# A change to a kernel

A Trainium2 kernel in raw Bass. Each change is traced through the code before it is run; then its result is given, and at the end why.

## The inputs

From the reference program:

~~~python
D_MODEL = 1024
BATCH = 1
SEQ = 512
DEPTH = 2
DEC_BATCH = 8
DEC_SEQ = 1
PAST_LEN = 1024
PAGE_SIZE = 128
N_HEADS = 16
QK_NOPE = 64
QK_ROPE = 32
V_HEAD = 64
Q_LORA = 384
KV_LORA = 256
ROPE_THETA = 10000.0
ATTN_SCALE = (QK_NOPE + QK_ROPE) ** -0.5
Q_BLOCK = 128
POOL_WINDOWS = (2, 4, 8, 16)
N_POOL_GROUPS = len(POOL_WINDOWS)
POOL_GROUP_WIDTH = D_MODEL // N_POOL_GROUPS
POOL_CTX = max(POOL_WINDOWS) - 1
N_EXPERTS = 16
N_EXPERT_GROUPS = 4
EXPERTS_PER_GROUP = N_EXPERTS // N_EXPERT_GROUPS
TOP_K = 2
D_EXPERT = 512
N_MIXERS = 2
N_MLA_LAYERS = (DEPTH + 1) // 2
N_POOL_LAYERS = DEPTH // 2
ALPHA = (2 * DEPTH) ** 0.25
BETA = (8 * DEPTH) ** -0.25
LN_EPS = 1e-5
RMS_EPS = 1e-6
kernel_name = 'mla_pool_hybrid_shared_router_moe_deepnorm_step'
~~~

The reference program's inputs, by name, type and shape:

~~~text
x_prompt: float32 [1, 512, 1024]
x_sample: float32 [8, 1, 1024]
cache_ckv: float32 [1, 80, 128, 256]
cache_krope: float32 [1, 80, 128, 32]
state_pool: float32 [1, 8, 15, 1024]
page_table: int32 [8, 8]
w_dq: float32 [1, 1024, 384]
g_q: float32 [1, 384]
w_uq: float32 [1, 384, 1536]
w_dkv: float32 [1, 1024, 288]
g_kv: float32 [1, 256]
w_uk: float32 [1, 256, 16, 64]
w_uv: float32 [1, 256, 16, 64]
w_o: float32 [1, 1024, 1024]
w_pool: float32 [1, 4, 256, 256]
pool_scale: float32 [1, 1024]
w_router: float32 [1024, 16]
router_bias: float32 [16]
w_gate: float32 [2, 16, 1024, 512]
w_up: float32 [2, 16, 1024, 512]
w_down: float32 [2, 16, 512, 1024]
ln1_g: float32 [2, 1024]
ln1_b: float32 [2, 1024]
ln2_g: float32 [2, 1024]
ln2_b: float32 [2, 1024]
~~~

## The kernel

This version passes the check below. Parts that the changes do not touch are left out, as marked.

~~~python
from contextlib import ExitStack
import numpy as np
import concourse.bass as bass
from concourse import mybir
D = 1024
SEQ = 512
DB = 8
TOK = SEQ + DB
P = 128
NT = SEQ // P + 1
KD = D // P
H, NOPE, ROPE, VH = 16, 64, 32, 64
PAIRS = H // 2
QL, KVL = 384, 256
MQ, MKV = QL // P, KVL // P
HQ = NOPE + ROPE
PAGE, NPAGES, NPHYS = 128, 8, 80
PAST = PAGE * NPAGES
E, GROUPS, EPG, F = 16, 4, 4, 512
KF = F // P
CTX = 15
WINDOWS = (2, 4, 8, 16)
ALPHA = 4.0 ** 0.25
SCALE = HQ ** -0.5
LN_EPS, RMS_EPS = 1e-5, 1e-6
BIG = 1e30
HALF = TOK // 2
CAP = 96
KOV = (TOK - 1) // CAP
NOV = 10
TILES = E + NOV
BAND = P + CTX
F32 = mybir.dt.float32
I32 = mybir.dt.int32
ALU = mybir.AluOpType
ACT = mybir.ActivationFunctionType
AXX = mybir.AxisListType.X
def rows_of(i):
    return P if i < NT - 1 else DB
def constants():
    parts, place, at = [], {}, 0
    def put(name, a, *dims):
        nonlocal at
        full = np.zeros((P, int(np.prod(a.shape[1:]))), np.float32)
        full[:a.shape[0]] = a.reshape(a.shape[0], -1)
        parts.append(full)
        place[name] = (at, dims or a.shape[1:])
        at += full.shape[1]
    def rowwise(v):
        return np.broadcast_to(np.asarray(v, np.float32).reshape(1, -1), (P, np.size(v)))
# ... lines 51 to 62 left out
    def natural(t):
        out = np.zeros((P, NT, half), np.float32)
        for j in range(NT):
            out[:rows_of(j), j] = t[P * j:P * j + rows_of(j)]
        return out
# ... lines 68 to 71 left out
    band = np.zeros((P, 2, 4, BAND), np.float32)
# ... lines 73 to 103 left out
def build(nc, t, consts_shape, place):
    ctx = ExitStack()
    with ctx:
        def sem(name):
            return ctx.enter_context(nc.semaphore(name))
        def sb(name, shape, dt=F32):
            return ctx.enter_context(nc.sbuf_tensor(name, shape, dt))
        ring = [sb("ring0", [P, 12288]), sb("ring1", [P, 12288])]
        X = sb("X", [P, NT, D])
        gb = sb("gb", [P, 4, D])
        C = sb("C", list(consts_shape))
        wr = sb("wr", [P, KD, E])
# ... lines 116 to 118 left out
        PS = ctx.enter_context(nc.psum_tensor("PS", [P, 4096], F32))
        def view(buf, off, *dims):
            n = int(np.prod(dims))
            ap = buf[:, off:off + n]
            if len(dims) == 2:
                return ap.rearrange("p (a b) -> p a b", a=dims[0])
            if len(dims) == 3:
                return ap.rearrange("p (a b c) -> p a b c", a=dims[0], b=dims[1])
            return ap
        def const(name):
            off, dims = place[name]
            if len(dims) == 3:
                n = int(np.prod(dims))
                return C[:, off:off + n].rearrange("p (a b c) -> p a b c", a=dims[0], b=dims[1])
            return view(C, off, *dims)
        def bank(b, *dims, off=0):
            return view(PS, 512 * b + off, *(dims or (512,)))
        ident, ones, before = const("ident"), const("ones"), const("before")
        rope_q, cos_k, sin_k = const("rope_q"), const("cos_k"), const("sin_k")
        causal, own_sample = const("causal"), const("own_sample")
        band, band_s, own_s = const("band"), const("band_s"), const("own_s")
        slot0, slot_over, steps = const("slot0"), const("slot_over"), const("steps")
        before_e, earlier, prefer = const("before_e"), const("earlier"), const("prefer")
        no_row = const("no_row")
        real_row, over_k, even_k, expert = (const(n) for n in ("real_row", "over_k", "even_k", "expert"))
        ln_eps, rms_eps = const("ln_eps"), const("rms_eps")
        wg = [view(r, 0, KD, F) for r in ring]
        wu = [view(r, 4096, KD, F) for r in ring]
        wd = [view(r, 8192, KF, D) for r in ring]
        R0, R1 = ring
        wo = view(R0, 0, KD, D)
        V = view(R0, 8192, 4, D)
        kraw = view(R0, 8192, NT, ROPE)
        krot = view(R0, 8192 + 160, NT, ROPE)
        gkv = view(R0, 8192 + 320, KVL)
        rtmp = view(R0, 8192 + 576, 4, 80)
        rq = view(R0, 8192 + 900, TOK)
        sqj = view(R0, 8192 + 1420, KVL)
        kdup = view(R0, 8192 + 1680, NT, 4, ROPE)
        wdq = view(R1, 0, KD, QL)
        wdkv = view(R1, 3072, KD, KVL + ROPE)
        sq = view(R1, 5376, MQ, TOK)
        prob = view(R1, 0, 4, 512)
        probT = view(R1, 2048, 2, 512)
# ... lines 163 to 175 left out
        XT = view(arena, 7168, KD, TOK)
        xr = [[view(R0, 8192 + 1024 * s, KD, P) for s in range(2)], [view(arena, 7168 + 1024 * s, KD, P) for s in range(2)]]
        wukT = view(arena, 7168, PAIRS, KVL)
        qlat = view(arena, 9216, MKV, DB, H)
        olat = view(arena, 9472, MKV, DB, H)
        ps_s = view(arena, 9728, PAST + DB)
        psT_s = view(arena, 10760, NPAGES + 1, H)
        wuv = view(arena, 11328, MKV, D)
        cq = view(arena, 13376, MQ, TOK)
        qs = view(arena, 7000, PAIRS, 16)
        qr = view(arena, 14936, DB, H)
        xe = [view(arena, 768 * s, CAP // 32, D // 4) for s in range(2)]
        xeT = [view(arena, 2048 + 768 * s, KD, CAP) for s in range(2)]
# ... lines 189 to 197 left out
        RT = 11328
        def rt(n, *dims):
            nonlocal RT
            v = view(arena, RT, *(dims or (n,)))
            RT += n
            return v
# ... lines 204 to 232 left out
        ZSTEP = -(-(TILES + 2) // (PAIRS - 2))
        xs = nc.dram_tensor("expert_rows", (ZSTEP * (PAIRS - 2) * CAP, D), F32).ap()
        yd = nc.dram_tensor("expert_out", (TILES * CAP, D), F32).ap()
# ... lines 236 to 256 left out
        wq_even, wq_odd, q_ps, q_ev, for_act, act_ev = (
            sem(n) for n in ("wq_even", "wq_odd", "q_ps", "q_ev", "for_act", "act_ev"))
# ... lines 259 to 277 left out
        def expert_sems(L):
            two = ("wg_ld", "wu_ld", "wd_ld", "xe_ld", "y_st", "gate_ps", "up_ps", "down_ps")
            one = ("xeT_set", "sg_set", "h_set", "y_set")
            return {n: [sem(f"{n}{s}_{L}") for s in range(2)] for n in two} | {n: sem(f"{n}_{L}") for n in one}
        S = [expert_sems(0), expert_sems(1)]
        block = ctx.enter_context(nc.Block())
        def bcast(row, n=P):
            return row.unsqueeze(0).to_broadcast([n] + list(row.shape))
        turn_bank = [4, 5, 7]
        page_bank = [4, 5, 3]
        def score(i):
            return bank((2, 2, 1, 0)[i], P * (i + 1), off=256 if i == 0 else 0)
        def scored(i):
            return min(4 - i, 4) if i > 1 else 4
        def hold(eng, s, value):
            eng.wait_ge(s, value)
            if not isinstance(value, int):
                eng.sem_inc(passed, 1)
        @block.sync
        def _(sp):
# ... lines 298 to 308 left out
            def load_pair(j):
                sp.dma_start(wqn, t["w_uq"][0].rearrange("(m p) n -> p m n", p=P)[:, :, bass.ds(2 * HQ * j, 2 * HQ)]
                             ).then_inc(wqn_ld, 16)
                sp.dma_start(wuk, t["w_uk"][0].rearrange("(m p) h d -> p m (h d)", p=P)[:, :, bass.ds(P * j, P)]
                             ).then_inc(wuk_ld, 16)
            load_pair(0)
            sp.dma_start(wuv, t["w_uv"][0].rearrange("(m p) h d -> p m (h d)", p=P)).then_inc(wuv_ld, 16)
            sp.dma_start(wr[:, :, :], t["w_router"].rearrange("(k p) n -> p k n", p=P)).then_inc(router_ld, 16)
            sp.dma_start(bias_row, bcast(t["router_bias"])).then_inc(router_ld, 16)
            sp.dma_start(gb[:, 0, :], bcast(t["ln1_g"][0])).then_inc(gb_ld[0][0], 16)
# ... lines 319 to 328 left out
            sp.dma_start(t["o_kr_s"][0, :, 0, :], krot[0:DB, 4, :]).then_inc(latent_st, 16)
            sp.dma_start(t["o_pool_s"][0, :, 0:CTX - 1, :], t["state_pool"][0, :, 1:CTX, :]).then_inc(out_st, 16)
            sp.wait_ge(wq_odd, 1)
            sp.wait_ge(for_act, 3)
            load_pair(1)
            def load_pages(b, s):
                for n in range(NPAGES):
                    page = sp.value_load(page_ids[0:1, bass.ds(b * NPAGES + n, 1)], min_val=0, max_val=NPHYS - 1)
                    sp.dma_start(ckp[s][:, n, :], t["cache_ckv"][0, bass.ds(page, 1), :, :].rearrange("a p d -> (a p) d")
                                 ).then_inc(page_ld[s], 16)
# ... lines 339 to 343 left out
            with sp.Fori(2, PAIRS) as j:
# ... lines 345 to 347 left out
                sp.dma_start(xs[bass.ds(ZSTEP * CAP * (j - 2), ZSTEP * CAP), :].rearrange("(a p) d -> p a d", p=CAP),
                             zeros.to_broadcast([CAP, ZSTEP, D])).then_inc(zero_st, 16)
            sp.dma_start(yd[E * CAP:, :].rearrange("(a p) d -> p a d", p=CAP), zeros.to_broadcast([CAP, NOV, D])
                         ).then_inc(zero_st, 16)
# ... lines 352 to 356 left out
            load_pages(DB - 1, 1)
            def load_expert(L, e, s, gate_free=None, up_free=None, down_free=None):
                q = S[L]
                if gate_free:
# ... lines 361 to 371 left out
            for L in range(2):
# ... lines 373 to 376 left out
                else:
# ... lines 378 to 380 left out
                    sp.dma_start(pscale, bcast(t["pool_scale"][0])).then_inc(st_ld, 16)
                    sp.dma_start(state[0:DB * CTX, :], t["state_pool"][0].rearrange("b c d -> (b c) d")).then_inc(st_ld, 16)
                    sp.wait_ge(ln_out[0], 2 * NT)
                    sp.dma_start(t["o_pool_p"][0, 0, :, :], X[P - CTX:P, 3, :]).then_inc(pool_out, 16)
                    sp.dma_start(t["o_pool_s"][0, :, CTX - 1, :], X[0:DB, 4, :]).then_inc(pool_out, 16)
                    load_expert(1, 1, 0, (S[0]["gate_ps"][1], nh), (S[0]["up_ps"][1], 2 * nh), (S[0]["down_ps"][1], nh))
                sp.wait_ge(tab_set, 2 * L + 2)
# ... lines 388 to 400 left out
        def _(pe):
            turns = [0]
            def turn():
                n = turns[0]
                turns[0] += 1
                if n >= 3:
                    pe.wait_ge(turn_ev, n - 2)
                return turn_bank[n % 3]
            def transpose_x(i, g, b):
                n = rows_of(i)
                for kk in range(4):
                    last = nc.tensor.transpose(bank(b, 4, P)[:, kk, 0:n], X[0:n, i, P * (4 * g + kk):P * (4 * g + kk + 1)],
                                               ident[0:n, 0:n])
                return last
            for i in range(NT):
                pe.wait_ge(x_ld[i], 16 if i else 32)
                for g in range(2):
                    n = 2 * i + g
# ... lines 419 to 433 left out
            def sum_squares():
                pe.wait_ge(c_ld, 16)
                pe.wait_ge(cq_squared, 2 * MQ)
                pe.wait_ge(cq_copied, 2 * MQ)
                for hf in range(2):
                    for m in range(MQ):
                        last = nc.tensor.matmul(bank(hf, HALF), ones, sq[:, m, HALF * hf:HALF * (hf + 1)],
                                                start=(m == 0), stop=(m == MQ - 1))
                    last.then_inc(cq_sum, 1)
# ... lines 443 to 465 left out
            def project_q(parity, hf, b):
                for m in range(MQ):
                    last = nc.tensor.matmul(bank(b, HALF), wuq[:, m, P * parity:P * (parity + 1)],
                                            cq[:, m, HALF * hf:HALF * (hf + 1)], start=(m == 0), stop=(m == MQ - 1))
                last.then_inc(q_ps, 1)
            def q_even(j, first):
                pe.wait_ge(wq_even, j + 1)
                if not first:
                    pe.wait_ge(act_ev, 3 if isinstance(j, int) and j == 1 else 4 * j - 2)
                project_q(0, 0, 4)
                if not first:
                    pe.wait_ge(act_ev, 4 * j - 1)
                project_q(0, 1, 7)
            def v_both(j):
                pe.wait_ge(q_ev, 4 * j + 1)
                for i in range(4):
                    for c in range(MKV):
                        last = nc.tensor.matmul(bank(4, 4, P)[:, i, :], ckT[:, c, P * i:P * (i + 1)],
                                                wuv[:, c, bass.ds(P * j, P)], start=(c == 0), stop=(c == MKV - 1))
                last.then_inc(for_act, 1)
            def q_odd(j, first):
                pe.wait_ge(wq_odd, j + 1)
                pe.wait_ge(q_ev, 4 * j + 2)
                project_q(1, 0, 7)
                pe.wait_ge(act_ev, 1 if first else 4 * j)
                project_q(1, 1, 4)
            def k_both(j):
                pe.wait_ge(q_ev, 4 * j + 3)
                pe.wait_ge(wuk_ld, 16 * (j + 1))
                for c in range(MKV):
                    last = nc.tensor.matmul(bank(7), wuk[:, c, :], ckT[:, c, 0:SEQ], start=(c == 0), stop=(c == MKV - 1))
                last.then_inc(for_act, 1)
                pe.wait_ge(q_ev, 4 * j + 4)
                for c in range(MKV):
                    last = nc.tensor.transpose(bank(4, MKV, P)[:, c, :], wuk[:, c, :], ident)
                last.then_inc(for_act, 1)
            def scores(par):
                for i in (3, 2, 1, 0):
                    nc.tensor.matmul(score(i), qT[par][:, P * i:P * (i + 1)], kT[par][:, 0:P * (i + 1)],
                                     start=True, stop=True).then_inc(s_ps, 1)
            def attend(p, par, meanwhile):
                def turned(i):
                    hold(pe, exp_set, 8 * p + 4 * par + 4 - i)
                    for k in range(i + 1):
                        last = nc.tensor.transpose(bank(5 + i % 2, 4, P)[:, k, :], prob[:, i, P * k:P * (k + 1)], ident)
                    last.then_inc(t_ps, 1)
                def weighed(i):
                    hold(pe, pt_ev[i % 2], 4 * p + 2 * par + (3 - i) // 2 + 1)
                    for k in range(i + 1):
                        last = nc.tensor.matmul(bank(3, 4, VH, off=256 * par)[:, i, :], probT[:, i % 2, P * k:P * (k + 1)],
                                                V[:, k, bass.ds(P * p + VH * par, VH)], start=(k == 0), stop=(k == i))
                    return last
                turned(3)
                turned(2)
                if meanwhile:
                    meanwhile(p + 1)
                if par:
                    pe.wait_ge(o_ev, 2 * p + 1)
                weighed(3)
                turned(1)
                weighed(2)
                turned(0)
                weighed(1)
                weighed(0).then_inc(o_ps, 1)
            def turn_heads(p):
                pe.wait_ge(o_ev, 2 * p + 2)
                for i in range(4):
                    last = nc.tensor.transpose(bank(7, 4, P)[:, i, :], osb[:, i, :], ident)
                last.then_inc(for_act, 1)
            def pair(p, after_one, more):
                pe.wait_ge(q_ev, 4 * p + 4)
                pe.wait_ge(act_ev, 4 * p + 2)
                scores(0)
                if after_one:
                    turn_heads(p - 1)
                if more:
                    q_even(p + 1, False)
                attend(p, 0, v_both if more else None)
                scores(1)
                if more:
                    q_odd(p + 1, False)
                attend(p, 1, k_both if more else None)
            pe.wait_ge(cq_done, 1)
            pe.wait_ge(ck_ev, NT)
            pe.wait_ge(wuv_ld, 16)
            q_even(0, True)
            v_both(0)
            q_odd(0, True)
            k_both(0)
            pe.wait_ge(q_ev, 4)
            pe.wait_ge(kr_ready, 3)
            pair(0, False, True)
            with pe.Fori(1, PAIRS - 1) as p:
                pair(p, True, True)
            pair(PAIRS - 1, True, False)
            turn_heads(PAIRS - 1)
            def latent_q():
                pe.wait_ge(ln_z[0], 4)
                for j in range(PAIRS):
                    for c in range(MKV):
                        last = nc.tensor.matmul(bank(3, MKV, PAIRS, 16)[:, c, j, :], wukT[:, j, P * c:P * (c + 1)], qs[:, j, :],
                                                start=True, stop=True)
                last.then_inc(ql_ps, 1)
            def turn_pages(b, s, use):
                pe.wait_ge(page_ld[s], 16 * NPAGES * use)
                n = 0
                for c in range(3):
                    if c == MKV:
                        pe.wait_ge(kr_dup, b + 1)
                    for hf in range(2):
                        if n >= 3:
                            pe.wait_ge(tp_ev[(n - 3) % 2], 3 * b + (n - 3) // 2 + 1)
                        elif n == 2 and isinstance(b, int) and b == 0:
                            pe.wait_ge(qb_set, 1)
                        for a in range(4):
                            pg = 4 * hf + a
                            src = (ckp[s][:, pg, P * c:P * (c + 1)] if c < MKV
                                   else krp[s][:, pg, :, :].rearrange("p a b -> p (a b)"))
                            last = nc.tensor.transpose(bank(page_bank[n % 3], 4, P)[:, a, :], src, ident)
                        last.then_inc(tp_ps, 1)
                        n += 1
            def turn_latent_out(b):
                hold(pe, onat_set, b + 1)
                for c in range(MKV):
                    last = nc.tensor.transpose(bank(7, MKV, H, off=256)[:, c, :], onat[0:H, P * c:P * (c + 1)], ident[0:H, 0:H])
                last.then_inc(ol_ps, 1)
            def sample(b, s, before, after_one, following):
                pe.wait_ge(tp_ev[0], 3 * b + 3)
                pe.wait_ge(tp_ev[1], 3 * b + 3)
# ... lines 595 to 615 left out
            def weigh_pages(b, s):
                pe.wait_ge(spT_ev, b + 1)
                for n in range(NPAGES):
                    nc.tensor.matmul(bank(7, KVL)[0:H, :], psT_s[:, n, :], ckp[s][:, n, :], start=(n == 0), stop=False)
                nc.tensor.matmul(bank(7, KVL)[0:H, :], psT_s[0:DB, NPAGES, :], ckv[0:DB, 4, :], start=False, stop=True
                                 ).then_inc(pv_ps, 1)
            def samples():
                sample(0, 0, None, False, (1, 1, 1))
                with pe.Fori(0, (DB - 2) // 3) as u:
                    for d in (1, 2, 3):
                        sample(3 * u + d, d % 3, (d - 1) % 3, True, (3 * u + d + 1, (d + 1) % 3, u + 1 + (d + 1) // 3))
                sample(DB - 1, 1, 0, True, None)
                weigh_pages(DB - 1, 1)
                turn_latent_out(DB - 1)
                pe.wait_ge(ol_ev, DB)
                for j in range(PAIRS):
                    for c in range(MKV):
                        last = nc.tensor.matmul(bank(3, PAIRS, DB, 2, off=256)[:, j, :, :], wuv[:, c, P * j:P * (j + 1)],
                                                olat[:, c, :, 2 * j:2 * j + 2], start=(c == 0), stop=(c == MKV - 1))
                last.then_inc(uv_ps, 1)
            def mix(L, i):
                n, b0 = rows_of(i), 2 * (i % 2)
                if i >= 2:
                    pe.wait_ge(ln_z[L], i - 1)
                if i == NT - 1:
                    for k in range(KD):
                        for g in range(4):
                            out = bank(0, 256)[32 * g:32 * g + n, :]
                            if L == 0:
                                last = nc.tensor.matmul(out, oT[:, k, SEQ:TOK], wo[:, k, 256 * g:256 * (g + 1)],
                                                        start=(k == 0), stop=(k == KD - 1))
                            elif k < 2:
                                last = nc.tensor.matmul(out, poolT[:, 2 * g + k, SEQ:TOK], wpool[:, 2 * g + k, :],
                                                        start=(k == 0), stop=(k == 1))
                elif L == 0:
                    for hf in range(2):
                        for k in range(KD):
                            last = nc.tensor.matmul(bank(b0 + hf)[0:n, :], oT[:, k, P * i:P * i + n],
                                                    wo[:, k, 512 * hf:512 * (hf + 1)], start=(k == 0), stop=(k == KD - 1))
                else:
                    for g in range(4):
                        for kk in range(2):
                            last = nc.tensor.matmul(view(PS, 512 * b0 + 256 * g, 256)[0:n, :],
                                                    poolT[:, 2 * g + kk, P * i:P * i + n], wpool[:, 2 * g + kk, :],
                                                    start=(kk == 0), stop=(kk == 1))
                last.then_inc(mix_ps, 1)
            def pool(i):
                pe.wait_ge(ln_out[0], NT + i + 1)
                if i < 4:
                    for g in range(2):
                        b = turn()
                        for c in range(4):
                            k = 4 * g + c
                            out = bank(b, 4, P)[:, c, :]
                            last = nc.tensor.matmul(out, X[:, i, P * k:P * (k + 1)], band[:, min(i, 1), k // 2, 0:P],
                                                    start=True, stop=(i == 0))
                            if i:
                                last = nc.tensor.matmul(out[:, 0:CTX], X[:, i - 1, P * k:P * (k + 1)], band[:, 1, k // 2, P:BAND],
                                                        start=False, stop=True)
                        last.then_inc(turn_ps, 1)
                else:
                    b = turn()
                    pe.wait_ge(st_ld, 32)
                    for k in range(KD):
                        out = bank(b, KD, DB)[:, k, :]
                        nc.tensor.matmul(out, state[0:DB * CTX, P * k:P * (k + 1)], band_s[0:DB * CTX, k // 2, :],
                                         start=True, stop=False)
                        last = nc.tensor.matmul(out, X[0:DB, 4, P * k:P * (k + 1)], own_s[0:DB, k // 2, :],
                                                start=False, stop=True)
                    last.then_inc(turn_ps, 1)
            def router(L, i):
                n = rows_of(i)
                pe.wait_ge(ln_out[L], i + 1)
                for g in range(2):
                    transpose_x(i, g, turn()).then_inc(turn_ps, 1)
                pe.wait_ge(turn_ev, turns[0])
                if i == 0:
                    pe.wait_ge(lg_zero, L + 1)
                for k in range(KD):
                    last = nc.tensor.matmul(bank(6, NT, E)[0:n, i, :], xr[L][i % 2][:, k, 0:n], wr[:, k, :],
                                            start=(k == 0), stop=(k == KD - 1))
                if i == NT - 1:
                    last.then_inc(lg_ps, 1)
            def counts(L):
                pe.wait_ge(sel_set, L + 1)
                nc.tensor.matmul(bank(6, NT * E, off=128), before, r_sel, start=True, stop=True)
                last = nc.tensor.matmul(bank(6, NT * E, off=208), ones, r_sel, start=True, stop=True)
                last.then_inc(cnt_ps, 1)
            def experts(L):
                q = S[L]
                def tile(u, s):
                    tl = 2 * u + s
                    w = 1 - s
                    pe.wait_ge(q["xeT_set"], tl + 1)
                    pe.wait_ge(q["wg_ld"][w], 16 * (u + 1))
                    for f in range(KF):
                        for k in range(KD):
                            last = nc.tensor.matmul(bank(s, KF, CAP)[:, f, :], wg[w][:, k, P * f:P * (f + 1)], xeT[s][:, k, :],
                                                    start=(k == 0), stop=(k == KD - 1))
                    last.then_inc(q["gate_ps"][s], 1)
                    pe.wait_ge(q["wu_ld"][w], 16 * (u + 1))
                    for f in range(KF):
                        out = bank(2 + s, KF, CAP)[:, f, :] if f < KF - 1 else bank(6 + s, CAP)
                        for k in range(KD):
                            last = nc.tensor.matmul(out, wu[w][:, k, P * f:P * (f + 1)], xeT[s][:, k, :],
                                                    start=(k == 0), stop=(k == KD - 1))
                        if f >= KF - 2:
                            last.then_inc(q["up_ps"][s], 1)
                    pe.wait_ge(q["h_set"], 2 * tl + 1)
                    pe.wait_ge(q["wd_ld"][w], 16 * (u + 1))
                    pe.wait_ge(q["y_set"], 2 * tl + 2)
                    for blocks in (range(KF - 1), (KF - 1,)):
                        if KF - 1 in blocks:
                            pe.wait_ge(q["h_set"], 2 * tl + 2)
                        for hf in range(2):
# ... lines 731 to 739 left out
            pe.wait_ge(wo_ld, 16)
            pe.wait_ge(act_ev, 4 * PAIRS)
            pe.sem_inc(pv_ps, 2)
            pe.wait_ge(router_ld, 32)
# ... lines 744 to 759 left out
            def pool_then(i):
                pool(i)
                pool_turns.append(turns[0])
            def mix_pooled(i):
                pe.wait_ge(turn_ev, pool_turns[i])
                if i == 0:
                    pe.wait_ge(wp_ready, 1)
                mix(1, i)
# ... lines 768 to 778 left out
        def _(pool_e):
            nc.gpsimd.memset(zero_src, 0.0).then_inc(zero_set, 1)
            def copy_even():
                nc.gpsimd.tensor_copy(wuq[:, :, 0:HQ], wqn[:, :, 0:HQ])
                nc.gpsimd.tensor_copy(wuq[:, :, 96:112], wqn[:, :, 80:96])
                nc.gpsimd.tensor_copy(wuq[:, :, 112:128], wqn[:, :, 64:80]).then_inc(wq_even, 1)
            def copy_odd():
                nc.gpsimd.tensor_copy(wuq[:, :, 128:160], wqn[:, :, 160:192])
                nc.gpsimd.tensor_copy(wuq[:, :, 160:176], wqn[:, :, 176:192])
                nc.gpsimd.tensor_copy(wuq[:, :, 176:192], wqn[:, :, 160:176])
                nc.gpsimd.tensor_copy(wuq[:, :, 192:256], wqn[:, :, 96:160]).then_inc(wq_odd, 1)
# ... lines 790 to 798 left out
            def load_keys(b, s):
                for n in range(NPAGES):
                    page = pool_e.value_load(page_ids[0:1, bass.ds(b * NPAGES + n, 1)], min_val=0, max_val=NPHYS - 1)
                    pool_e.dma_start(krp[s][:, n, 0, :], t["cache_krope"][0, bass.ds(page, 1), :, :].rearrange("a p d -> (a p) d")
                                     ).then_inc(kr_ld, 16)
                hold(pool_e, kr_ld, 16 * NPAGES * (b + 1))
                nc.gpsimd.tensor_copy(krp[s][:, :, 1:4, :], krp[s][:, :, 0:1, :].to_broadcast([P, NPAGES, 3, ROPE])
                                      ).then_inc(kr_dup, 1)
            def shift(L, i):
                n = rows_of(i)
                if i == 0:
                    hold(pool_e, gb_ld[L][1], 32)
                hold(pool_e, ln_gam[L], i + 1)
                nc.gpsimd.tensor_tensor(X[0:n, i, :], X[0:n, i, :], gb[0:n, 3, :], ALU.add).then_inc(ln_out[L], 1)
# ... lines 813 to 822 left out
            for L in range(2):
# ... lines 824 to 827 left out
                for i in range(NT):
                    for idx in (idx_a, idx_b):
                        pool_e.indirect_dma_start(
                            xs[:, :], bass.IndirectOffsetOnAxis(ap=idx[0:rows_of(i), i:i + 1], axis=0),
                            X[0:rows_of(i), i, :], None).then_inc(scat, 16)
                hold(pool_e, scat, 160 * (L + 1))
                if L == 0:
# ... lines 835 to 841 left out
                def gather(i):
                    n, s = rows_of(i), i % 3
                    if i >= 3:
                        hold(pool_e, ln_z[L], NT + i - 2)
                    for idx, y in ((idx_a, ya), (idx_b, yb)):
                        pool_e.indirect_dma_start(y[s][0:n, :], None, yd[:, :],
                                                  bass.IndirectOffsetOnAxis(ap=idx[0:n, i:i + 1], axis=0)).then_inc(gath[s], 16)
                for i in range(3):
                    gather(i)
# ... lines 851 to 861 left out
        def _(act):
            act.wait_ge(kraw_zero, 1)
            for i in range(NT):
                act.wait_ge(xt_ps, 2 * i + 2)
                nc.scalar.activation(XT[:, 4:8, P * i:P * i + rows_of(i)], bank((2 * i + 1) % 4, 4, P)[:, :, 0:rows_of(i)],
                                     ACT.Copy).then_inc(xt_ev[1], 1)
            for n in range(2 * MQ):
                act.wait_ge(cq_copied, n + 1)
# ... lines 870 to 881 left out
                if i == 0:
                    for hf in range(2):
                        act.wait_ge(cq_sum, hf + 1)
                        nc.scalar.activation(rq[:, HALF * hf:HALF * (hf + 1)], bank(hf, HALF), ACT.Sqrt, scale=1.0 / QL,
                                             bias=rms_eps).then_inc(rq_std, 1)
            for i in range(NT):
                n = rows_of(i)
                act.wait_ge(ck_ps, i + 1)
                nc.scalar.activation(ckT[:, :, P * i:P * i + n], bank(6 + i % 2, 3, P)[:, :, 0:n], ACT.Copy).then_inc(ck_ev, 1)
            def take_v(j, n):
                act.wait_ge(for_act, n)
                nc.scalar.activation(V[:, :, bass.ds(P * j, P)], bank(4, 4, P), ACT.Copy).then_inc(act_ev, 1)
            def take_k(j, n):
                act.wait_ge(for_act, n)
                nc.scalar.activation(kT[0][0:64, :], bank(7)[0:64, :], ACT.Copy)
                nc.scalar.activation(kT[1][64:128, :], bank(7)[64:128, :], ACT.Copy).then_inc(act_ev, 1)
                act.wait_ge(for_act, n + 1)
                nc.scalar.activation(wukT[:, bass.ds(j, 1), :], bank(4, 1, KVL), ACT.Copy).then_inc(act_ev, 1)
            def exps(p, par):
                for i in (3, 2, 1, 0):
                    act.wait_ge(min_set, 8 * p + 4 * par + scored(i))
                    c = 4 * par + i
                    nc.scalar.activation(prob[:, i, 0:P * (i + 1)], score(i), ACT.Exp, scale=-1.0,
                                         bias=mneg[:, c:c + 1], accum_out=rsum[:, c:c + 1]).then_inc(exp_set, 1)
            def take_probs(p, par, i):
                act.wait_ge(t_ps, 8 * p + 4 * par + 4 - i)
                nc.scalar.activation(probT[:, 1, 0:P * (i + 1)], bank(6, P * (i + 1)), ACT.Copy).then_inc(pt_ev[1], 1)
            def take_heads(p, n):
                act.wait_ge(for_act, n)
                nc.scalar.activation(oT[:, bass.ds(p, 1), 0:SEQ], bank(7, 1, SEQ), ACT.Copy).then_inc(act_ev, 1)
            def pair(p, after_one, more):
                if after_one:
                    take_heads(p - 1, 4 * p + 3)
                exps(p, 0)
                take_probs(p, 0, 3)
                if more:
                    take_v(p + 1, 4 * p + 4)
                take_probs(p, 0, 1)
                exps(p, 1)
                take_probs(p, 1, 3)
                if more:
                    take_k(p + 1, 4 * p + 5)
                take_probs(p, 1, 1)
            act.wait_ge(rq_std, 2)
            act.wait_ge(cq_done, 1)
            act.wait_ge(latent_st, 16 * 10)
            take_v(0, 1)
            take_k(0, 2)
            pair(0, False, True)
            with act.Fori(1, PAIRS - 1) as p:
                pair(p, True, True)
            pair(PAIRS - 1, True, False)
            take_heads(PAIRS - 1, 4 * PAIRS)
            turns = [0]
            def take_turn(dst, src_dims, cols=None):
                n = turns[0]
                turns[0] += 1
                act.wait_ge(turn_ps, n + 1)
                src = bank(turn_bank[n % 3], *src_dims)
                nc.scalar.activation(dst, src if cols is None else src[:, :, 0:cols], ACT.Copy).then_inc(turn_ev, 1)
            def deviation(L, which, i):
                n = rows_of(i)
                act.wait_ge(ln_agg[L], NT * which + i + 1)
                nc.scalar.activation(std[0:n, i:i + 1], mv[0:n, i, 1:2], ACT.Sqrt, bias=ln_eps[0:n, :]).then_inc(ln_std[L], 1)
            def normalise(L, i):
                n = rows_of(i)
                deviation(L, 1, i)
                act.wait_ge(ln_rstd[L], i + 1)
                nc.scalar.activation(X[0:n, i, :], X[0:n, i, :], ACT.Identity, scale=rstd[0:n, i:i + 1],
                                     bias=nmr[0:n, i:i + 1]).then_inc(ln_nrm[L], 1)
            def take_rows(L, i):
                for g in range(2):
                    take_turn(xr[L][i % 2][:, 4 * g:4 * g + 4, 0:rows_of(i)], (4, P), rows_of(i))
            def experts(L):
                q = S[L]
                def load_rows(s, first):
                    for c in range(4):
                        act.dma_start(xe[s][32 * c:32 * (c + 1), :, :],
                                         xs[first, 256 * c:256 * (c + 1)].rearrange("(a j) d -> j a d", j=32)
                                         ).then_inc(q["xe_ld"][s], 16)
# ... lines 962 to 969 left out
                for i in range(NT):
                    n = rows_of(i)
                    nc.scalar.activation(X[0:n, i, :], X[0:n, i, :], ACT.Copy, scale=ALPHA).then_inc(xscaled, 1)
                def tile(u, s, stored):
                    tl = 2 * u + s
                    act.wait_ge(q["xeT_set"], tl + 1)
                    load_rows(s, bass.ds(CAP * (tl + 2), CAP))
                    act.wait_ge(q["gate_ps"][s], u + 1)
                    nc.scalar.activation(sg[s], bank(s, KF, CAP), ACT.Silu).then_inc(q["sg_set"], 1)
                    act.wait_ge(q["down_ps"][s], u + 1)
                    if stored:
                        act.wait_ge(q["y_st"][s], 16 * u)
                    nc.scalar.activation(ys[s][0:CAP, 0:512], bank(4)[0:CAP, :], ACT.Copy).then_inc(q["y_set"], 1)
                    act.wait_ge(q["y_set"], 2 * tl + 4)
                    act.dma_start(yd[bass.ds(CAP * tl, CAP), :], ys[s][0:CAP, :]).then_inc(q["y_st"][s], 16)
                tile(0, 0, False)
                tile(0, 1, False)
# ... lines 987 to 989 left out
            def take_pages(b):
                for n in (1, 3, 5):
                    act.wait_ge(tp_ps, 6 * b + n + 1)
                    nc.scalar.activation(kpT[:, n // 2, 512:1024], bank(page_bank[n % 3]), ACT.Copy).then_inc(tp_ev[1], 1)
            def take_latent_out(b):
                act.wait_ge(ol_ps, b + 1)
                nc.scalar.activation(olat[:, :, bass.ds(b, 1), :], bank(7, MKV, 1, H, off=256), ACT.Copy).then_inc(ol_ev, 1)
            def sample(b, after_one, more):
                act.wait_ge(smin_set, b + 1)
                nc.scalar.activation(ps_s[0:H, :], view(PS, 0, PAST + DB)[0:H, :], ACT.Exp, scale=-1.0,
                                     bias=s_mneg[0:H, :], accum_out=s_sum[0:H, :]).then_inc(sexp_set, 1)
                if more:
                    take_pages(b + 1)
                if after_one:
                    take_latent_out(b - 1)
            def samples():
                sample(0, False, True)
                with act.Fori(1, DB - 1) as b:
                    sample(b, True, True)
                sample(DB - 1, True, False)
                take_latent_out(DB - 1)
            deviation(0, 0, 0)
            for i in range(1, 4):
                take_rows(0, i - 1)
                deviation(0, 0, i)
            act.wait_ge(zero_st, 16 * (PAIRS - 1))
            take_pages(0)
            take_rows(0, 3)
# ... lines 1018 to 1041 left out
        def _(dve):
            chain = [0]
            def link(ins):
                chain[0] += 1
                ins.then_inc(dve_step, 1)
                dve.wait_ge(dve_step, chain[0])
            def mark(ins):
                chain[0] += 1
                ins.then_inc(dve_step, 1)
                return chain[0]
            def after(count):
                dve.wait_ge(dve_step, count)
# ... lines 1054 to 1108 left out
            def mins(p, par):
                for i in (3, 2, 1, 0):
                    hold(dve, s_ps, 8 * p + 4 * par + scored(i))
                    w = P * (i + 1)
                    sc = score(i)
                    v.tensor_tensor_reduce(sc, sc, causal[:, SEQ - w:SEQ], 1.0, BIG, ALU.add, ALU.min,
                                           mneg[:, 4 * par + i:4 * par + i + 1]).then_inc(min_set, 1)
            def take_probs(p, par):
                for i in (2, 0):
                    dve.wait_ge(t_ps, 8 * p + 4 * par + 4 - i)
                    v.tensor_copy(probT[:, 0, 0:P * (i + 1)], bank(5, P * (i + 1))).then_inc(pt_ev[0], 1)
            def head_out(p, par):
                dve.wait_ge(exp_set, 8 * p + 4 * par + 4)
                v.reciprocal(rinv[:, 4 * par:4 * par + 4], rsum[:, 4 * par:4 * par + 4]).then_inc(rinv_set, 1)
                dve.wait_ge(rinv_set, 2 * p + par + 1)
                dve.wait_ge(o_ps, 2 * p + par + 1)
                v.tensor_tensor(osb[:, :, VH * par:VH * (par + 1)], bank(3, 4, VH, off=256 * par),
                                rinv[:, 4 * par:4 * par + 4].unsqueeze(2).to_broadcast([P, 4, VH]), ALU.mult).then_inc(o_ev, 1)
            def pair(p, more):
                for par in range(2):
                    mins(p, par)
                    if more:
                        take_q(p + 1, par, 0, 4 * p + 5 + 2 * par)
                        take_q(p + 1, par, 1, 4 * p + 6 + 2 * par)
                    take_probs(p, par)
                    head_out(p, par)
# ... lines 1135 to 1140 left out
            def set_qb(b, s):
                v.tensor_copy(qb[s][:, 0:MKV, :].unsqueeze(2), qlat[:, :, bass.ds(b, 1), :])
                v.tensor_copy(qb[s][:, MKV:MKV + 1, :], qr[:, bass.ds(b, 1), :]).then_inc(qb_set, 1)
            def take_pages(b):
                for n in (0, 2, 4):
                    dve.wait_ge(tp_ps, 6 * b + n + 1)
                    v.tensor_copy(kpT[:, n // 2, 0:512], bank(page_bank[n % 3])).then_inc(tp_ev[0], 1)
            def latent_out(b):
                dve.wait_ge(pv_ps, b + 3)
                v.tensor_scalar(onat[0:H, :], bank(7, KVL)[0:H, :], s_inv[0:H, :], None, ALU.mult).then_inc(onat_set, 1)
            def sample(b, after_one, more_in):
                if more_in is not None:
                    set_qb(b + 1, more_in)
# ... lines 1154 to 1217 left out
            def norm1(L, i):
                n = rows_of(i)
                x, gains, offsets = X[0:n, i, :], gb[0:n, 0, :], gb[0:n, 1, :]
                stats(L, 0, i)
                if i == 0:
                    dve.wait_ge(gb_ld[L][0], 32)
                dve.wait_ge(ln_agg[L], i + 1)
                link(v.scalar_tensor_tensor(out=x, in0=x, scalar=mv[0:n, i, 0:1], in1=gains, op0=ALU.subtract, op1=ALU.mult))
                dve.wait_ge(ln_std[L], i + 1)
                link(v.reciprocal(rstd[0:n, i:i + 1], std[0:n, i:i + 1]))
                v.scalar_tensor_tensor(out=x, in0=x, scalar=rstd[0:n, i:i + 1], in1=offsets, op0=ALU.mult, op1=ALU.add
                                       ).then_inc(ln_out[L], 1)
            def spread(L, i):
                n = rows_of(i)
                dve.wait_ge(ln_std[L], NT + i + 1)
                link(v.reciprocal(rstd[0:n, i:i + 1], std[0:n, i:i + 1]))
                v.tensor_scalar(nmr[0:n, i:i + 1], mv[0:n, i, 0:1], rstd[0:n, i:i + 1], -1.0, ALU.mult, ALU.mult).then_inc(ln_rstd[L], 1)
            def gain(L, i):
                n = rows_of(i)
                dve.wait_ge(ln_nrm[L], i + 1)
                if i == 0:
                    dve.wait_ge(gb_ld[L][1], 32)
                v.tensor_tensor(X[0:n, i, :], X[0:n, i, :], gb[0:n, 2, :], ALU.mult).then_inc(ln_gam[L], 1)
            def route(L):
                def five(a):
                    return a.rearrange("p (a b) -> p a b", a=NT)
                def by_group(a):
                    return a.rearrange("p (a b) -> p a b", b=EPG)
# ... lines 1246 to 1339 left out
                def turn_rows(s):
                    v.transpose(xeT[s].rearrange("p m (a j) -> p a m j", j=32).bitcast(mybir.dt.uint32),
                                xe[s].rearrange("p a (i m) -> p a m i", i=32).bitcast(mybir.dt.uint32)
                                ).then_inc(q["xeT_set"], 1)
# ... lines 1344 to 1400 left out
_INS = ["x_prompt", "x_sample", "cache_ckv", "cache_krope", "state_pool", "page_table", "w_dq", "g_q", "w_uq", "w_dkv",
        "g_kv", "w_uk", "w_uv", "w_o", "w_pool", "pool_scale", "w_router", "router_bias", "w_gate", "w_up", "w_down",
        "ln1_g", "ln1_b", "ln2_g", "ln2_b"]
_OUTS = [("o_y_p", (1, SEQ, D)), ("o_y_s", (DB, 1, D)), ("o_ckv_p", (1, 1, SEQ, KVL)), ("o_kr_p", (1, 1, SEQ, ROPE)),
         ("o_pool_p", (1, 1, CTX, D)), ("o_ckv_s", (1, DB, 1, KVL)), ("o_kr_s", (1, DB, 1, ROPE)),
         ("o_pool_s", (1, DB, CTX, D))]
def kernel(**inputs):
# ... lines 1408 to 1414 left out
    for name, a in arrays.items():
        t[name] = nc.dram_tensor(name, a.shape, mybir.dt.from_np(a.dtype), kind="ExternalInput").ap()
    for name, shape in _OUTS:
        t[name] = nc.dram_tensor(name, shape, F32, kind="ExternalOutput").ap()
# ... lines 1419 to 1422 left out
~~~

## The check

Each version is built for the chip and then run in the instruction-level simulator with its race detector on. The run must end, and the outputs must be finite and agree with the reference within bounds. A version can fail by a data race, a semaphore race, a deadlock, NaN or inf, wrong values, a read of memory that it has not written, or a refusal by the build. The simulator fills memory that was never written with NaN and refuses most reads of bytes that still belong to an earlier tile.

## Change 1, to the kernel above

~~~diff
--- before.py
+++ after.py
@@ -147,7 +147,7 @@
         wd = [view(r, 8192, KF, D) for r in ring]
         R0, R1 = ring
         wo = view(R0, 0, KD, D)
-        V = view(R0, 8192, 4, D)
+        V = [view(R0, 8192, 4, P), view(R0, 8192 + 512, 4, P)]
         kraw = view(R0, 8192, NT, ROPE)
         krot = view(R0, 8192 + 160, NT, ROPE)
         gkv = view(R0, 8192 + 320, KVL)
@@ -503,7 +503,7 @@
                 for i in (3, 2, 1, 0):
                     nc.tensor.matmul(score(i), qT[par][:, P * i:P * (i + 1)], kT[par][:, 0:P * (i + 1)],
                                      start=True, stop=True).then_inc(s_ps, 1)
-            def attend(p, par, meanwhile):
+            def attend(p, odd, par, meanwhile):
                 def turned(i):
                     hold(pe, exp_set, 8 * p + 4 * par + 4 - i)
                     for k in range(i + 1):
@@ -512,8 +512,10 @@
                 def weighed(i):
                     hold(pe, pt_ev[i % 2], 4 * p + 2 * par + (3 - i) // 2 + 1)
                     for k in range(i + 1):
-                        last = nc.tensor.matmul(bank(3, 4, VH, off=256 * par)[:, i, :], probT[:, i % 2, P * k:P * (k + 1)],
-                                                V[:, k, bass.ds(P * p + VH * par, VH)], start=(k == 0), stop=(k == i))
+                        for at in (0, 64):
+                            last = nc.tensor.matmul(bank(3, 4, VH, off=256 * par)[at:at + 64, i, :],
+                                                    probT[:, i % 2, P * k + at:P * k + at + 64],
+                                                    V[odd][:, k, VH * par:VH * (par + 1)], start=(k == 0), stop=(k == i))
                     return last
                 turned(3)
                 turned(2)
@@ -532,7 +534,7 @@
                 for i in range(4):
                     last = nc.tensor.transpose(bank(7, 4, P)[:, i, :], osb[:, i, :], ident)
                 last.then_inc(for_act, 1)
-            def pair(p, after_one, more):
+            def pair(p, odd, after_one, more):
                 pe.wait_ge(q_ev, 4 * p + 4)
                 pe.wait_ge(act_ev, 4 * p + 2)
                 scores(0)
@@ -540,11 +542,11 @@
                     turn_heads(p - 1)
                 if more:
                     q_even(p + 1, False)
-                attend(p, 0, v_both if more else None)
+                attend(p, odd, 0, v_both if more else None)
                 scores(1)
                 if more:
                     q_odd(p + 1, False)
-                attend(p, 1, k_both if more else None)
+                attend(p, odd, 1, k_both if more else None)
             pe.wait_ge(cq_done, 1)
             pe.wait_ge(ck_ev, NT)
             pe.wait_ge(wuv_ld, 16)
@@ -554,17 +556,19 @@
             k_both(0)
             pe.wait_ge(q_ev, 4)
             pe.wait_ge(kr_ready, 3)
-            pair(0, False, True)
-            with pe.Fori(1, PAIRS - 1) as p:
-                pair(p, True, True)
-            pair(PAIRS - 1, True, False)
+            pair(0, 0, False, True)
+            with pe.Fori(0, PAIRS // 2 - 1) as u:
+                pair(2 * u + 1, 1, True, True)
+                pair(2 * u + 2, 0, True, True)
+            pair(PAIRS - 1, 1, True, False)
             turn_heads(PAIRS - 1)
             def latent_q():
                 pe.wait_ge(ln_z[0], 4)
                 for j in range(PAIRS):
                     for c in range(MKV):
-                        last = nc.tensor.matmul(bank(3, MKV, PAIRS, 16)[:, c, j, :], wukT[:, j, P * c:P * (c + 1)], qs[:, j, :],
-                                                start=True, stop=True)
+                        for at in (0, 64):
+                            last = nc.tensor.matmul(bank(3, MKV, PAIRS, 16)[at:at + 64, c, j, :],
+                                                    wukT[:, j, P * c + at:P * c + at + 64], qs[:, j, :], start=True, stop=True)
                 last.then_inc(ql_ps, 1)
             def turn_pages(b, s, use):
                 pe.wait_ge(page_ld[s], 16 * NPAGES * use)
@@ -630,8 +634,10 @@
                 pe.wait_ge(ol_ev, DB)
                 for j in range(PAIRS):
                     for c in range(MKV):
-                        last = nc.tensor.matmul(bank(3, PAIRS, DB, 2, off=256)[:, j, :, :], wuv[:, c, P * j:P * (j + 1)],
-                                                olat[:, c, :, 2 * j:2 * j + 2], start=(c == 0), stop=(c == MKV - 1))
+                        for at in (0, 64):
+                            last = nc.tensor.matmul(bank(3, PAIRS, DB, 2, off=256)[at:at + 64, j, :, :],
+                                                    wuv[:, c, P * j + at:P * j + at + 64], olat[:, c, :, 2 * j:2 * j + 2],
+                                                    start=(c == 0), stop=(c == MKV - 1))
                 last.then_inc(uv_ps, 1)
             def mix(L, i):
                 n, b0 = rows_of(i), 2 * (i % 2)
@@ -667,11 +673,12 @@
                         for c in range(4):
                             k = 4 * g + c
                             out = bank(b, 4, P)[:, c, :]
-                            last = nc.tensor.matmul(out, X[:, i, P * k:P * (k + 1)], band[:, min(i, 1), k // 2, 0:P],
-                                                    start=True, stop=(i == 0))
-                            if i:
-                                last = nc.tensor.matmul(out[:, 0:CTX], X[:, i - 1, P * k:P * (k + 1)], band[:, 1, k // 2, P:BAND],
-                                                        start=False, stop=True)
+                            for at in (0, 64):
+                                last = nc.tensor.matmul(out[at:at + 64, :], X[:, i, P * k + at:P * k + at + 64],
+                                                        band[:, min(i, 1), k // 2, 0:P], start=True, stop=(i == 0))
+                            for at in (0, 64) if i else ():
+                                last = nc.tensor.matmul(out[at:at + 64, 0:CTX], X[:, i - 1, P * k + at:P * k + at + 64],
+                                                        band[:, 1, k // 2, P:BAND], start=False, stop=True)
                         last.then_inc(turn_ps, 1)
                 else:
                     b = turn()
@@ -692,8 +699,10 @@
                 if i == 0:
                     pe.wait_ge(lg_zero, L + 1)
                 for k in range(KD):
-                    last = nc.tensor.matmul(bank(6, NT, E)[0:n, i, :], xr[L][i % 2][:, k, 0:n], wr[:, k, :],
-                                            start=(k == 0), stop=(k == KD - 1))
+                    for at in range(0, n, 64):
+                        m = min(64, n - at)
+                        last = nc.tensor.matmul(bank(6, NT, E)[at:at + m, i, :], xr[L][i % 2][:, k, at:at + m], wr[:, k, :],
+                                                start=(k == 0), stop=(k == KD - 1))
                 if i == NT - 1:
                     last.then_inc(lg_ps, 1)
             def counts(L):
@@ -710,15 +719,17 @@
                     pe.wait_ge(q["wg_ld"][w], 16 * (u + 1))
                     for f in range(KF):
                         for k in range(KD):
-                            last = nc.tensor.matmul(bank(s, KF, CAP)[:, f, :], wg[w][:, k, P * f:P * (f + 1)], xeT[s][:, k, :],
-                                                    start=(k == 0), stop=(k == KD - 1))
+                            for at in (0, 64):
+                                last = nc.tensor.matmul(bank(s, KF, CAP)[at:at + 64, f, :], wg[w][:, k, P * f + at:P * f + at + 64],
+                                                        xeT[s][:, k, :], start=(k == 0), stop=(k == KD - 1))
                     last.then_inc(q["gate_ps"][s], 1)
                     pe.wait_ge(q["wu_ld"][w], 16 * (u + 1))
                     for f in range(KF):
                         out = bank(2 + s, KF, CAP)[:, f, :] if f < KF - 1 else bank(6 + s, CAP)
                         for k in range(KD):
-                            last = nc.tensor.matmul(out, wu[w][:, k, P * f:P * (f + 1)], xeT[s][:, k, :],
-                                                    start=(k == 0), stop=(k == KD - 1))
+                            for at in (0, 64):
+                                last = nc.tensor.matmul(out[at:at + 64, :], wu[w][:, k, P * f + at:P * f + at + 64],
+                                                        xeT[s][:, k, :], start=(k == 0), stop=(k == KD - 1))
                         if f >= KF - 2:
                             last.then_inc(q["up_ps"][s], 1)
                     pe.wait_ge(q["h_set"], 2 * tl + 1)
@@ -888,9 +899,9 @@
                 n = rows_of(i)
                 act.wait_ge(ck_ps, i + 1)
                 nc.scalar.activation(ckT[:, :, P * i:P * i + n], bank(6 + i % 2, 3, P)[:, :, 0:n], ACT.Copy).then_inc(ck_ev, 1)
-            def take_v(j, n):
+            def take_v(odd, n):
                 act.wait_ge(for_act, n)
-                nc.scalar.activation(V[:, :, bass.ds(P * j, P)], bank(4, 4, P), ACT.Copy).then_inc(act_ev, 1)
+                nc.scalar.activation(V[odd], bank(4, 4, P), ACT.Copy).then_inc(act_ev, 1)
             def take_k(j, n):
                 act.wait_ge(for_act, n)
                 nc.scalar.activation(kT[0][0:64, :], bank(7)[0:64, :], ACT.Copy)
@@ -909,13 +920,13 @@
             def take_heads(p, n):
                 act.wait_ge(for_act, n)
                 nc.scalar.activation(oT[:, bass.ds(p, 1), 0:SEQ], bank(7, 1, SEQ), ACT.Copy).then_inc(act_ev, 1)
-            def pair(p, after_one, more):
+            def pair(p, odd, after_one, more):
                 if after_one:
                     take_heads(p - 1, 4 * p + 3)
                 exps(p, 0)
                 take_probs(p, 0, 3)
                 if more:
-                    take_v(p + 1, 4 * p + 4)
+                    take_v(1 - odd, 4 * p + 4)
                 take_probs(p, 0, 1)
                 exps(p, 1)
                 take_probs(p, 1, 3)
@@ -927,10 +938,11 @@
             act.wait_ge(latent_st, 16 * 10)
             take_v(0, 1)
             take_k(0, 2)
-            pair(0, False, True)
-            with act.Fori(1, PAIRS - 1) as p:
-                pair(p, True, True)
-            pair(PAIRS - 1, True, False)
+            pair(0, 0, False, True)
+            with act.Fori(0, PAIRS // 2 - 1) as u:
+                pair(2 * u + 1, 1, True, True)
+                pair(2 * u + 2, 0, True, True)
+            pair(PAIRS - 1, 1, True, False)
             take_heads(PAIRS - 1, 4 * PAIRS)
             turns = [0]
             def take_turn(dst, src_dims, cols=None):
~~~

### Trace

**Step 1. Hunks in order.**
- `V`: one [4, 1024] view at R0 offset 8192 becomes two [4, 128] views, at 8192..8703 and 8704..9215.
- `attend` takes `odd`. `weighed` splits each matmul into output partitions 0..63 and 64..127 of bank 3 and reads `V[odd]`.
- PE `pair` takes `odd`. Its loop becomes `Fori(0, PAIRS // 2 - 1)` with two pairs per trip.
- `latent_q` (bank 3) and the `uv_ps` product (bank 3, offset 256) are split at 64.
- `pool` (turn banks), `router` (bank 6), and expert gate and up (banks 0-3, 6, 7) are split at 64.
- ACT `take_v` writes `V[odd]`, and ACT `pair` and its loop change as on PE.

**Step 2. Loop coverage.** `PAIRS // 2 - 1` = 3. The trips give u=0: pairs 1, 2; u=1: pairs 3, 4; u=2: pairs 5, 6. Pair 0 comes before and pair 7 after, as before. `odd` is 0,1,0,1,...,0,1, which is p mod 2 on both engines. `take_v(1 - odd, ...)` in pair p writes the buffer of p+1: pair 0 writes V[1], pair 1 writes V[0], pair 6 writes V[1], and pair 7 has `more` false. The first write, `take_v(0, 1)`, is V[0]. DVE keeps its own loop, and semaphore counts depend only on p.

**Step 3. Semaphore arithmetic.** `for_act`: `v_both(0)` brings 1 and `k_both(0)` 2 and 3. Pair 0 then brings 4 (`v_both(1)`), 5, 6. Pair 1 brings 7 (`turn_heads(0)`), 8, 9, 10. ACT waits 4p+4 for V: 4 at p=0, 8 at p=1, 28 at p=6. `take_heads` waits 4p+3 = 7 at p=1. These agree. `act_ev`: 1 after V(0), 2 and 3 after `take_k(0)`, 4 after V(1), 5, 6, then 7 (heads 0), 8 (V 2), 9, 10. With p = 2u+1 the expressions stay linear in the loop variable, like `3 * u + d` in `samples`. The special case `isinstance(j, int) and j == 1` still meets the integer only from pair 0. `hold` still sees integers for pairs 0 and 7 and expressions for the six between, so its additions to `passed` keep their number.

**Step 4. Is V filled before it is read?** `weighed` in pair p reads `V[odd]` after `pe.wait_ge(act_ev, 4 * p + 2)`. At p=0 the value 2 lies beyond V(0)'s increment 1. At p=1 the value 6 lies beyond V(1)'s 4. At p=7 it is 30, and V(7) gave 28. The ACT queue is strict FIFO, and each V write carries its own increment. The write covers the full [128, 4, 128]. The read `V[odd][:, k, VH * par:VH * (par + 1)]` is columns 0..63 or 64..127 of that block, the head formerly at `P * p + VH * par`. No element is unwritten.

**Step 5. Does the second buffer get overwritten while still read?** V(p+1) replaces V(p-1). Its write waits for `for_act` 4p+4, which the last matmul of `v_both(p+1)` raises in the middle of `attend(p, odd, 0, v_both)`. All `weighed` matmuls of pair p-1 were issued before it. The Trainium skill's TensorE page states that matmuls start and complete in program order, so that completion covers those reads. For p=1, V[0] is rewritten at `for_act` 8, after pair 0's last `weighed(0)`. Meanwhile pair p reads the other buffer. The hazard closes.

**Step 6. New bytes in the shared region.** Old `take_v(0)` touched offsets 0..127, 1024..1151, 2048..2175 and 3072..3199. Now it touches 0..511: `kraw` 0..159, `krot` 160..319 and part of `gkv` 320..575. Could `krot` or `gkv` still be needed? ACT first waits `latent_st` 160, after which the latent stores have finished reading. It also waits `for_act` 1, which follows PE's `pe.wait_ge(ck_ev, NT)`. That wait follows the three-chunk results in banks 6 and 7, whose sources lie downstream of the normalised latent and the rotated keys. The lines writing `kdup` and using `gkv` are left out. The old first write hit part of `kdup` at 2048 under the same waits, so the printed gates already had to follow the key stage.

V[1], 512..1023, is written at `for_act` 4. It covers the end of `gkv`, `rtmp` 576..895 and part of `rq`. `act.wait_ge(cq_done, 1)` precedes it for `rq`. `rtmp` has 4×80 elements, and 80 = NT×16 is the size of the key rotation. Formerly pair 4's V reached these bytes while later `take_q` calls remained, so a use there would already have collided. Take_q is left out; nothing printed uses `rtmp` late.

`xr[0]` starts at the same 8192 after attention, as it did over the old V, and no new late reader of V exists.

**Step 7. Legality of 64-row outputs.** The start partitions are 0 and 64, which are legal column tiles. M is 64, K stays 128, and the widest N in the split matmuls is 128. The stationary slices are [128, 64]: `probT[..., P*k+at : P*k+at+64]`, `wukT`, `wuv`, `X`, `xr`, `wg`, `wu`, each the half belonging to its output rows. The router's last tile has n=8, giving `at`=0 and m=8 only. Both halves span all rows, so they are different column tiles, not different row tiles; the PSUM page allows column tiles one bank at once.

**Step 8. `has_written` under interleaving.** Does a half's `start=True` clear the other's open sum? The skill's PSUM page puts the zero region at bank × written quadrants. The halves hold quadrants 0-1 and 2-3, so they are disjoint. In `weighed(3)`, k=0 starts both halves, and k=1..3 add to each. The next i starts only when the previous column block has finished, and clearing bits keeps data. In `pool` with i=1, c=0: two starts, then two adds into columns 0..14 whose bits are set; c=1 starts afterwards. At i=0, `for at in (0, 64) if i else ()` iterates nothing and `last` is the upper half's matmul. Gate and up finish each f before the next. Bank 6 in the router likewise closes each i before starting the next.

**Step 9. Increments on `last`.** `last` is always the matmul at 64 (or the sole one for n=8), issued after the lower half. In-order completion makes `o_ps`, `ql_ps`, `uv_ps`, `turn_ps`, `lg_ps`, `gate_ps` and `up_ps` cover both halves. Increment counts stay one per block, because every `then_inc` stands outside the `at` loops; `up_ps` still fires at f=2 and f=3.

**Step 10. Weighing.** No fault followed from the printed lines. The riskiest new access is V[0]'s wider first write over `krot` and `gkv`, closed by `act.wait_ge(latent_st, 16 * 10)` with `ck_ev` behind `for_act` 1. The V rewrite closes on `act.wait_ge(for_act, n)` with in-order PE completion. The forecast is that the version passes, with residual doubt over left-out readers of the old scratch bytes.

Verdict before the run: it passes the check (chance of passing: 88 in 100).

### Result

The version passed the check. It also gave the right result on a Trainium2 chip.

## Why change 1 passed

A near version was refused by the build:

~~~text
AssertionError: matmul with a register-addressed operand needs every operand at partition 0; out starts at partition 64
  line 561, in _: pair(p, True, True)
  line 545, in pair: attend(p, 0, v_both if more else None)
  line 526, in attend: weighed(3)
  line 516, in weighed: last = nc.tensor.matmul(bank(3, 4, VH, off=256 * par)[at:at + 64, i, :],
~~~

From that version to this one (the hunks that bear on the fault; 4 others are left out):

~~~diff
--- before.py
+++ after.py
@@ -148,5 +148,5 @@
         R0, R1 = ring
         wo = view(R0, 0, KD, D)
-        V = view(R0, 8192, 4, D)
+        V = [view(R0, 8192, 4, P), view(R0, 8192 + 512, 4, P)]
         kraw = view(R0, 8192, NT, ROPE)
         krot = view(R0, 8192 + 160, NT, ROPE)
@@ -516,5 +516,5 @@
                             last = nc.tensor.matmul(bank(3, 4, VH, off=256 * par)[at:at + 64, i, :],
                                                     probT[:, i % 2, P * k + at:P * k + at + 64],
-                                                    V[:, k, bass.ds(P * p + VH * par, VH)], start=(k == 0), stop=(k == i))
+                                                    V[odd][:, k, VH * par:VH * (par + 1)], start=(k == 0), stop=(k == i))
                     return last
                 turned(3)
@@ -557,8 +557,9 @@
             pe.wait_ge(q_ev, 4)
             pe.wait_ge(kr_ready, 3)
-            pair(0, False, True)
-            with pe.Fori(1, PAIRS - 1) as p:
-                pair(p, True, True)
-            pair(PAIRS - 1, True, False)
+            pair(0, 0, False, True)
+            with pe.Fori(0, PAIRS // 2 - 1) as u:
+                pair(2 * u + 1, 1, True, True)
+                pair(2 * u + 2, 0, True, True)
+            pair(PAIRS - 1, 1, True, False)
             turn_heads(PAIRS - 1)
             def latent_q():
@@ -899,7 +900,7 @@
                 act.wait_ge(ck_ps, i + 1)
                 nc.scalar.activation(ckT[:, :, P * i:P * i + n], bank(6 + i % 2, 3, P)[:, :, 0:n], ACT.Copy).then_inc(ck_ev, 1)
-            def take_v(j, n):
+            def take_v(odd, n):
                 act.wait_ge(for_act, n)
-                nc.scalar.activation(V[:, :, bass.ds(P * j, P)], bank(4, 4, P), ACT.Copy).then_inc(act_ev, 1)
+                nc.scalar.activation(V[odd], bank(4, 4, P), ACT.Copy).then_inc(act_ev, 1)
             def take_k(j, n):
                 act.wait_ge(for_act, n)
@@ -926,5 +927,5 @@
                 take_probs(p, 0, 3)
                 if more:
-                    take_v(p + 1, 4 * p + 4)
+                    take_v(1 - odd, 4 * p + 4)
                 take_probs(p, 0, 1)
                 exps(p, 1)
@@ -938,8 +939,9 @@
             take_v(0, 1)
             take_k(0, 2)
-            pair(0, False, True)
-            with act.Fori(1, PAIRS - 1) as p:
-                pair(p, True, True)
-            pair(PAIRS - 1, True, False)
+            pair(0, 0, False, True)
+            with act.Fori(0, PAIRS // 2 - 1) as u:
+                pair(2 * u + 1, 1, True, True)
+                pair(2 * u + 2, 0, True, True)
+            pair(PAIRS - 1, 1, True, False)
             take_heads(PAIRS - 1, 4 * PAIRS)
             turns = [0]
~~~

The weakest place is `weighed`. Its output `[at:at + 64, i, :]` starts at partition 64 for the second half, and in the loop the pair number is a register.

The rule comes from the message, not from a skill page: "matmul with a register-addressed operand needs every operand at partition 0; out starts at partition 64". The near version read `V[:, k, bass.ds(P * p + VH * par, VH)]` inside `pe.Fori(1, PAIRS - 1)`. Its traceback names the looped `pair(p, True, True)`, not `pair(0, False, True)`, where `p` is an integer.

The passing version reads `V[odd][:, k, VH * par:VH * (par + 1)]`. Here `odd`, `par` and `k` are Python integers, so every operand address is static. The loop over `u` with two pairs per trip makes the parity static: 2u+1 takes 1 and 2u+2 takes 0. `take_v(1 - odd, ...)` fills the other buffer. Registers remain only in the wait values of `weighed`.

`v_both` keeps `wuv[:, c, bass.ds(P * j, P)]`, but its output `bank(4, 4, P)[:, i, :]` starts at partition 0. The other printed split matmuls index with Python integers.

Two buffers suffice. `act.wait_ge(for_act, n)` with n = 4p+4 follows pair p-1's reads in matmul order, and `act_ev` 4p+2 follows the fill, which is increment 1 for pair 0 and 4p afterwards.

The trace in hindsight. Steps 4 and 5 decided the buffer question: the fills sit at `act_ev` 1, 4 and 28 for pairs 0, 1 and 7, below the waits of 2, 6 and 30, and the rewrite of V[0] at `for_act` 8 follows pair 0's reads.

Step 7 accepted partitions 0 and 64 as column tiles, which holds, but did not ask whether an operand was register-addressed. That condition is what separates the refused version from this one, so the reason for `V[odd]` was missed.

Step 6 rested partly on left-out readers of `krot`, `gkv` and `rtmp`. The run settles that the wider early write does not break them in the simulator, and the chip's result was right.

To carry over. When a matmul's output is split so that one half starts at partition 64, check every operand of that matmul for an address formed from a loop register: this builder refuses the pair. A two-buffer rewrite with static parity then needs its fill and reuse waits counted.
